# A change to a kernel

A Trainium2 kernel in Tile. Each change is traced through the code before it is run; then its result is given, and at the end why.

## The inputs

From the reference program:

~~~python
D_MODEL = 1024
BATCH = 1
SEQ = 1024
DEPTH = 2
HEAD_DIM = 64
HEADS_MLA = 4
HEADS_DIL = 8
HEADS_DSA = 4
D_MIX = (HEADS_MLA + HEADS_DIL + HEADS_DSA) * HEAD_DIM
Q_LORA = 256
KV_LORA = 128
MLA_NOPE = 64
MLA_ROPE = 32
MLA_V = HEAD_DIM
DIL_PAIRS = ((128, 1), (512, 4), (2048, 16))
IDX_HEADS = 8
IDX_DIM = 32
DSA_TOPK = 256
D_FF = 2816
CONV_WIDTH = 3
ROPE_THETA = 500000.0
ROT_FRAC = 4
BLOCK = 128
NORM_EPS = 1e-6
DIL_PAD = 16 * BLOCK
IN_SPLITS = (Q_LORA, KV_LORA, MLA_ROPE,
             3 * HEADS_DIL * HEAD_DIM,
             3 * HEADS_DSA * HEAD_DIM,
             IDX_HEADS * IDX_DIM, IDX_DIM, IDX_HEADS)
N_IN = sum(IN_SPLITS)
kernel_name = "hybrid_mla_dilated_dsa_convffn"
_drawn_inputs = setup_inputs
def setup_inputs(seed: int = 0) -> dict:
    key = jax.random.key(seed)
    ks = jax.random.split(key, 16)
    f32 = jnp.float32
    def nrm(k, shape, scale):
        return jax.random.normal(k, shape, f32) * scale
    def gain(k, shape):
        return 1.0 + 0.02 * jax.random.normal(k, shape, f32)
    L = DEPTH
    return {
        "x": nrm(ks[0], (BATCH, SEQ, D_MODEL), 1.0),
        "g_attn": gain(ks[1], (L, D_MODEL)),
        "w_in": nrm(ks[2], (L, D_MODEL, N_IN), D_MODEL ** -0.5),
        "g_q_lat": gain(ks[3], (L, Q_LORA)),
        "w_uq": nrm(ks[4], (L, Q_LORA, HEADS_MLA * (MLA_NOPE + MLA_ROPE)), Q_LORA ** -0.5),
        "g_kv_lat": gain(ks[5], (L, KV_LORA)),
        "w_ukv": nrm(ks[6], (L, KV_LORA, HEADS_MLA * (MLA_NOPE + MLA_V)), KV_LORA ** -0.5),
        "w_o": nrm(ks[7], (L, D_MIX, D_MODEL), D_MIX ** -0.5),
        "g_ffn": gain(ks[8], (L, D_MODEL)),
        "w_up": nrm(ks[9], (L, D_MODEL, 2 * D_FF), D_MODEL ** -0.5),
        "conv_w": nrm(ks[10], (L, CONV_WIDTH, 2 * D_FF), CONV_WIDTH ** -0.5),
        "conv_b": nrm(ks[11], (L, 2 * D_FF), 0.01),
        "w_down": nrm(ks[12], (L, D_FF, D_MODEL), D_FF ** -0.5),
        "g_final": gain(ks[13], (D_MODEL,)),
    }
def setup_inputs(seed=0):
    import zlib
    import numpy as np
    out = dict(_drawn_inputs(seed))
    spreads = {}
    factors = {'g_attn': 4.487, 'g_q_lat': 8.0, 'g_kv_lat': 8.0, 'conv_b': 5.083, 'g_final': 2.743}
    for name, (base, spread) in spreads.items():
        noise = np.random.default_rng([zlib.crc32(name.encode()), seed]).standard_normal(out[name].shape)
        drawn = base * np.exp(spread * noise) if base else spread * noise
        out[name] = __import__('jax').numpy.asarray(drawn.astype(out[name].dtype))
    for name, factor in factors.items():
        out[name] = (out[name] * factor).astype(out[name].dtype)
    return out
~~~

## The kernel

This version passes the check below. Parts that the changes do not touch are left out, as marked.

~~~python
# ... lines 1 to 4 stand in the diff
from concourse import mybir
from concourse.masks import make_identity
F32 = mybir.dt.float32
F32R = mybir.dt.float32r
BF16 = mybir.dt.bfloat16
I32 = mybir.dt.int32
I8 = mybir.dt.int8
AF = mybir.ActivationFunctionType
ALU = mybir.AluOpType
DEPTH = 2
S = 1024
D = 1024
P = 128
NT = S // P
KD = D // P
FF = 2816
NFF = FF // P
# ... lines 22 to 33 stand in the diff
    def __init__(self, ctx, tc, a):
        self.ctx, self.tc, self.nc, self.a = ctx, tc, tc.nc, a
        pool = lambda *x, **k: ctx.enter_context(tc.tile_pool(*x, **k))
# ... lines 37 to 43 stand in the diff
        make_identity(nc, self.ident)
        self.rt = self.cons.tile([P, NT, 56], F32, name="rt")
# ... lines 46 to 59 stand in the diff
        nc = self.nc
        ms = self.sm(n, name="ms")
        for c in range(n):
            nc.vector.tensor_scalar(ms[:, c:c + 1], ss[:, c:c + 1], 1.0 / dims[c], EPS,
                                    op0=ALU.mult, op1=ALU.add)
        rs = self.sm(n, name="rs")
        nc.gpsimd.tensor_tensor(rs, ms, self.mhalf[:, :n], op=ALU.pow)
        return rs
    def split(self, hi, lo, src, he, le):
        nc = self.nc
        if he == "act":
            nc.scalar.activation(hi, src, AF.Copy)
        elif he == "dve":
            nc.vector.tensor_copy(hi, src)
        else:
            nc.gpsimd.tensor_scalar(hi, src, 1.0, 0.0, op0=ALU.mult, op1=ALU.add)
        (nc.vector if le == "dve" else nc.gpsimd).tensor_tensor(lo, src, r32(hi), op=ALU.subtract)
    def rope(self, z, t, heads, width, off, half, tabs, pool, out2=None):
        nc = self.nc
        c0 = tabs
        cos = self.rt[:, t, c0:c0 + half]
        sin = self.rt[:, t, c0 + half:c0 + 2 * half]
# ... lines 82 to 88 stand in the diff
        nc.vector.tensor_tensor(z4[:, :, 1], ta[:, :, 1], tb[:, :, 0], op=ALU.add)
    def new_hT(self):
        return {}
    def hT_tile(self, hT, half, kg, part):
        key = (half, kg, part)
        if key not in hT:
            hT[key] = self.main.tile([P, 4, 512], F32R, name=f"hT{half}{kg}{part}", tag="hT", bufs=8)
        return hT[key]
    def norm_tile(self, xt, t, gbc, pool, hT, inplace=False):
        nc = self.nc
        junk = self.big()
        ss = self.sm(1, name="ss")
        nc.scalar.activation(junk, xt, AF.Square, accum_out=ss)
        rs = self.rstd(ss, 1, [D])
        xn = xt if inplace else pool.tile([P, D], F32, name="nrm", tag="t4")
        nc.vector.scalar_tensor_tensor(xn, xt, rs, gbc, op0=ALU.mult, op1=ALU.mult)
        if hT is None:
            return xn
        half, c = divmod(t, 4)
        for kg in range(2):
            ps = self.tr()
            for k in range(4):
                nc.tensor.transpose(ps[:, k * P:(k + 1) * P], xn[:, (kg * 4 + k) * P:(kg * 4 + k + 1) * P], self.ident)
            hi = self.hT_tile(hT, half, kg, 0)[:, :, c * P:(c + 1) * P]
            lo = self.hT_tile(hT, half, kg, 1)[:, :, c * P:(c + 1) * P]
            ps3 = ps.rearrange("p (k n) -> p k n", k=4)
            nc.scalar.activation(hi, ps3, AF.Copy)
            nc.vector.tensor_tensor(lo, ps3, r32(hi), op=ALU.subtract)
    def gain(self, src, pool, tag="t4", bufs=3):
        g = pool.tile([P, D], F32, name="gbc", tag=tag, bufs=bufs)
        self.nc.sync.dma_start(g, bass.AP(tensor=src.tensor, offset=src.offset, ap=[[0, P], [1, D]]))
        return g
    def load_split_in(self, l, segs, pool, engines):
        nc = self.nc
        w = sum(b - a for a, b in segs)
        hi = pool.tile([P, KD, 384], F32R, name="wih", tag="wih", bufs=2)
        lo = pool.tile([P, KD, 384], F32R, name="wil", tag="wil", bufs=2)
        src = self.a["w_in"][l].rearrange("(k p) n -> p k n", p=P)
        for kk in range(4):
            raw = self.main.tile([P, 2, 512], F32, name="raw", tag="raw", bufs=3)
            o = 0
# ... lines 130 to 136 stand in the diff
        hi, lo, w = wc
        half, c = divmod(t, 4)
        ps = self.acc()
        n = 0
        for k in range(KD):
            kg, kk = divmod(k, 4)
            hh = hT[half, kg, 0][:, kk, c * P:(c + 1) * P]
            hl = hT[half, kg, 1][:, kk, c * P:(c + 1) * P]
            for l_, r_ in ((hh, hi), (hh, lo), (hl, hi)):
                nc.tensor.matmul(ps[:, :w], l_, r_[:, k, :w], start=(n == 0), stop=(n == 3 * KD - 1))
                n += 1
        return ps
    def indexer(self, zi, sc, pool, keep, causal_diag):
# ... lines 150 to 161 left out
        yield
        wi = self.small.tile([P, NT, 8], F32, name="wi", tag="wi", bufs=1)
        nc.vector.tensor_scalar(wi, zi[:, :, 288:296], 1.0 / 16.0, None, op0=ALU.mult)
        def qprep(h):
            qi = pool.tile([P, 768], F32R, name="qi", tag="qi", bufs=2)
            qx = pool.tile([P, NT - 2, 2, 2, 32], F32R, name="qx", tag="t4")
            qin = zi[:, 2:, None, 32 * h:32 * h + 32].to_broadcast([P, NT - 2, 2, 32])
            nc.vector.tensor_copy(qx[:, :, 0], qin)
# ... lines 170 to 176 stand in the diff
            return qi
        qn = qprep(0)
        yield
        for h in range(8):
            qi, qn = qn, qprep(h + 1) if h < 7 else None
            yield
            for i in range(2, NT):
                wd = (i + 1) * P
                ps = self.big()
                for n0 in range(0, wd, 512):
                    n1 = min(wd, n0 + 512)
# ... lines 188 to 198 left out
        st = lambda name, n, dt: self.small.tile([P, n], dt, name=name, tag=name, bufs=1)
# ... lines 200 to 208 left out
        def count(i, out, thr, op):
            junk = keep.tile([P, S], I8, name="junkv", tag="junkv", bufs=1)
# ... lines 211 to 231 left out
        for c, i in enumerate(va):
            wd = (i + 1) * P
# ... lines 234 to 247 left out
        for i in range(2, NT):
            wd = (i + 1) * P
# ... lines 250 to 253 left out
            nc.vector.tensor_tensor_scan(pre[:, :wd], self.one.to_broadcast([P, wd]), e[:, :wd], 0.0,
                                         op0=ALU.mult, op1=ALU.add)
            yield
            nc.vector.scalar_tensor_tensor(e[:, :wd], pre[:, :wd], nd, e[:, :wd], op0=ALU.is_gt, op1=ALU.mult)
            lt = tmp[2]
            nc.vector.tensor_scalar(lt[:, :wd], sc[i], th, -NEG, op0=ALU.is_lt, op1=ALU.mult)
            nc.vector.scalar_tensor_tensor(sc[i], e[:, :wd], -NEG, lt[:, :wd], op0=ALU.mult, op1=ALU.add)
            yield
    def mla_tile(self, t, ps, kpe, up, pool, outs):
# ... lines 263 to 275 stand in the diff
        ch = pool.tile([P, 384], F32R, name="ch", tag="ch", bufs=2)
# ... lines 277 to 282 stand in the diff
            hh, hl = ch[:, k * P:(k + 1) * P], cl[:, k * P:(k + 1) * P]
            for l_, r_ in ((hh, uqh), (hh, uql), (hl, uqh)):
                nc.tensor.matmul(q[:, :384], l_, r_[:, k], start=(n == 0), stop=(n == 5))
                n += 1
        st = pool.tile([P, 4, P], F32, name="qst", tag="zst", bufs=3)
        nc.scalar.activation(st[:, :, 0:96], q[:, :384].rearrange("p (h e) -> p h e", h=4), AF.Copy, scale=-(96.0 ** -0.5))
        self.rope(st, t, 4, P, 64, 16, 0, pool)
        nc.vector.tensor_copy(st[:, :, 96:128], st[:, :, 64:96])
        nc.sync.dma_start(outs[0][:, t], st)
        kv = self.acc()
# ... lines 293 to 296 left out
        st = pool.tile([P, 4, P], F32, name="kst", tag="zst", bufs=3)
# ... lines 298 to 301 left out
        st = pool.tile([P, 4, 64], F32, name="vst", tag="zst", bufs=3)
        nc.scalar.activation(st, kv4[:, :, 64:], AF.Copy)
        nc.sync.dma_start(outs[2][:, t], st)
    def attn_prep(self, H, pool):
        nc = self.nc
        q, k, v = H["load"]()
        QA = pool.tile([P, S], F32R, name="QA", tag="QA", bufs=2)
        QB = pool.tile([P, S], F32R, name="QB", tag="QB", bufs=2)
        KS = pool.tile([P, S], F32R, name="KS", tag="KS", bufs=2)
        KL = None
        if H["mla"]:
            KL = pool.tile([64, S], F32R, name="KL", tag="kx", bufs=1)
        else:
            kx = pool.tile([P, NT, 2, 64], F32R, name="kx", tag="kx", bufs=1)
            nc.vector.tensor_copy(kx[:, :, 0], k)
            nc.gpsimd.tensor_tensor(kx[:, :, 1], k, r32(kx[:, :, 0]), op=ALU.subtract)
            k = r32(kx).rearrange("p t a b -> p t (a b)")
            qx = pool.tile([P, NT, 2, 64], F32, name="qx", tag="qx", bufs=1)
            nc.gpsimd.tensor_scalar(qx, q[:, :, None, :].to_broadcast([P, NT, 2, 64]), -0.125, 0.0,
                                    op0=ALU.mult, op1=ALU.add)
            q = qx.rearrange("p t a b -> p t (a b)")
        VS = pool.tile([P, NT, P], F32R, name="VS", tag="VS", bufs=2)
        H["ops"] = (QA, QB, KS, KL, VS)
        yield
        for g in range(2):
            cs = slice(g * 512, (g + 1) * 512)
            ps = self.tr()
            for c in range(4):
                nc.tensor.transpose(ps[:, c * P:(c + 1) * P], k[:, 4 * g + c], self.ident)
            nc.scalar.activation(KS[:, cs], ps, AF.Copy)
            if H["mla"]:
                nc.vector.tensor_tensor(KL[:, cs], ps[:64], r32(KS[:64, cs]), op=ALU.subtract)
                nc.vector.tensor_tensor(KS[96:, cs], ps[96:], r32(KS[96:, cs]), op=ALU.subtract)
            yield
            ps = self.tr()
            for c in range(4):
                nc.tensor.transpose(ps[:, c * P:(c + 1) * P], q[:, 4 * g + c], self.ident)
# ... lines 339 to 345 stand in the diff
        nc = self.nc
        QA, QB, KS, KL, _ = H["ops"]
# ... lines 348 to 364 stand in the diff
            nc.vector.reciprocal(rl, ls)
            nc.gpsimd.tensor_scalar(pt, pt, rl, 0.0, op0=ALU.mult, op1=ALU.add)
            H["pt"][i] = pt
            yield
    def attn_values(self, H, g, pool):
        nc = self.nc
        VS = H["ops"][4]
        pb, mix, Pt = H["pb"], H["mix"](), H["pt"]
        o = self.acc()
        nj = 4 * g + 4
        for j in range(nj):
            i0 = max(j, 4 * g)
            off = (i0 - 4 * g) * P
# ... lines 378 to 385 stand in the diff
            nc.tensor.matmul(o[:, off:], VS[:, j], pl[:, off:], start=False, stop=(j == nj - 1))
            yield
        tmp = pool.tile([64, 512], F32, name="otmp", tag="otmp", bufs=1)
        nc.scalar.activation(tmp, o[64:], AF.Copy)
        nc.vector.tensor_tensor(mix[g][pb:pb + 64], o[:64], tmp, op=ALU.add)
        if pb and g:
            H["fin"]()
        yield
    def layer(self, l, hT, sc_pool):
        nc, tc, a = self.nc, self.tc, self.a
        zD = {}
        for c in range(6):
            zD[c] = self.dram.tile([P, NT, 384], F32, name=f"z{l}_{c}")
        qD = self.dram.tile([P, NT, 4, P], F32, name=f"q{l}")
# ... lines 400 to 409 stand in the diff
                    x0[t] = pool.tile([P, D], F32, name="x0", tag="t4")
# ... lines 411 to 440 stand in the diff
                nc.sync.dma_start(g, bass.AP(tensor=s.tensor, offset=s.offset, ap=[[0, P], [1, n]]))
            bg = self.indexer(zi, sc, pool, sc_pool, diag)
            def step(n):
                for _ in range(n):
# ... lines 445 to 457 stand in the diff
                for t in range(NT):
                    ps = self.in_proj(hT, wc, t)
                    with tc.high_priority(HP):
                        st = pool.tile([P, 6, 64], F32, name="zst", tag="zst", bufs=3)
                        nc.scalar.activation(st.rearrange("p h e -> p (h e)"), ps[:, :384], AF.Copy)
                        if heads[c]:
                            self.rope(st[:, :heads[c]], t, heads[c], 64, 0, 8, 32, pool)
                        nc.sync.dma_start(zD[c][:, t], st.rearrange("p h e -> p (h e)"))
                    step(STEPS[1])
                wc = wn
# ... lines 468 to 474 stand in the diff
            nc.sync.dma_start(dil, a["dilmask"])
            def zload(col, name):
                c, o = divmod(col, 384)
                z = self.main.tile([P, NT, P], F32, name=name, tag="raw", bufs=3)
                nc.sync.dma_start(z, zD[c][:, :, o:o + P])
                return z
            def strip(m):
                return lambda i: m[:, S - (i + 1) * P:]
            def fin(kb, mix):
                kg, kk = divmod(kb, 4)
                for g in range(2):
                    hi = self.hT_tile(mixh, g, kg, 0)[:, kk]
                    lo = self.hT_tile(mixh, g, kg, 1)[:, kk]
                    nc.scalar.activation(hi, mix[g], AF.Copy)
                    nc.gpsimd.tensor_tensor(lo, mix[g], r32(hi), op=ALU.subtract)
            heads = []
            for kb in range(8):
                pair = {}
                def load(pair=pair, kb=kb, e=0):
                    if kb < 2:
                        if e == 0:
                            pair["v"] = self.main.tile([P, NT, 2, 64], F32, name="zv", tag="raw", bufs=3)
                            nc.sync.dma_start(pair["v"], vD[:, :, 2 * kb:2 * kb + 2])
                        kz = self.main.tile([P, NT, P], F32, name="zk", tag="raw", bufs=3)
                        nc.sync.dma_start(kz, kD[:, :, 2 * kb + e])
                        qz = self.main.tile([P, NT, P], F32, name="zq", tag="raw", bufs=3)
                        nc.sync.dma_start(qz, qD[:, :, 2 * kb + e])
                        return qz, kz, pair["v"][:, :, e]
                    if e == 0:
                        base, n, hp = (0, 4, kb - 2) if kb < 6 else (1536, 2, kb - 6)
                        pair["k"] = zload(base + (n + hp) * P, "zk")
                        pair["q"] = zload(base + hp * P, "zq")
                        pair["v"] = zload(base + (2 * n + hp) * P, "zv")
# ... lines 508 to 514 stand in the diff
                elif kb < 6:
                    mf = strip(dil)
                else:
                    mf = lambda i: strip(caus)(i) if i < 2 else sc[i]
                for e in range(2):
                    heads.append({"mla": kb < 2, "pb": 64 * e, "mask": mf, "pt": {}, "mix": getmix,
                                  "load": lambda load=load, e=e: load(e=e),
                                  "fin": lambda pair=pair, kb=kb: fin(kb, pair["mix"])})
            def weave(*gens):
                gens = list(gens)
                while gens:
                    for g_ in list(gens):
# ... lines 527 to 554 stand in the diff
            nc.sync.dma_start(craw[:, 0:3], a["conv_w"][l].rearrange("j (c p) -> c j p", p=P))
            nc.sync.dma_start(craw[:, 3], a["conv_b"][l].rearrange("(c p) -> c p", p=P))
            cps = self.tr()
# ... lines 558 to 563 left out
            hT = {}
# ... lines 565 to 567 left out
            for t in range(NT):
# ... lines 569 to 571 left out
                for n in range(2):
                    ps = self.acc()
                    i = 0
                    for k in range(KD):
                        kg, kk = divmod(k, 4)
# ... lines 577 to 583 left out
                    nc.vector.tensor_tensor(xs, ps, xs, op=ALU.add)
                x.append(xt)
                if t >= 4:
                    norm(t - 4)
            for t in range(4, NT):
                norm(t)
            up_src = a["w_up"][l].rearrange("(k p) n -> p k n", p=P)
            def up(ch):
                raw = self.main.tile([P, 2, 512], F32, name="raw", tag="raw", bufs=3)
# ... lines 593 to 599 stand in the diff
                ps = self.big()
                for half in range(2):
                    o = ps[:, half * 512:(half + 1) * 512]
                    i = 0
                    for k in range(KD):
                        kg, kk = divmod(k, 4)
                        hh, hl = hT[half, kg, 0][:, kk], hT[half, kg, 1][:, kk]
                        for l_, r_ in ((hi[:, k], hh), (hi[:, k], hl), (lo[:, k], hh)):
                            nc.tensor.matmul(o, l_, r_, start=(i == 0), stop=(i == 3 * KD - 1))
                            i += 1
                y = pool.tile([P, S], F32, name="y", tag="t4")
                nc.scalar.activation(y, ps, AF.Identity, bias=cw[:, 3, ch:ch + 1], scale=cw[:, 2, ch:ch + 1])
                nc.vector.scalar_tensor_tensor(y[:, 1:], ps[:, :S - 1], cw[:, 1, ch:ch + 1], y[:, 1:],
                                               op0=ALU.mult, op1=ALU.add)
# ... lines 614 to 639 stand in the diff
                        ps = self.acc()
                        i = 0
                        for (ah, al), (wh, wl) in zip(acts, wds):
                            ts_, ns = slice(t * P, (t + 1) * P), slice(n * 512, (n + 1) * 512)
                            for l_, r_ in ((ah[:, ts_], wh[:, ns]), (ah[:, ts_], wl[:, ns]), (al[:, ts_], wh[:, ns])):
                                nc.tensor.matmul(ps, l_, r_, start=(i == 0), stop=(i == 3 * G - 1))
                                i += 1
# ... lines 647 to 658 stand in the diff
        xprev = [a["x"][t * P:(t + 1) * P, :] for t in range(NT)]
        for l in range(DEPTH):
            xspill = [self.dram.tile([P, D], F32, name=f"xs{l}_{t}") for t in range(NT)] if l < DEPTH - 1 else None
            with tc.tile_pool(name=f"sc_{l}", bufs=1, reuse_waits="tile") as sc_pool:
                mixh = self.layer(l, hT, sc_pool)
            hT = {}
            self.ffn(l, mixh, xprev, xspill, hT)
            xprev = xspill
def consts():
    th = np.float32(500000.0)
    cols = []
# ... lines 670 to 676 left out
    causal = np.where(d >= 0, 0.0, -NEG).astype(np.float32)
# ... lines 678 to 701 left out
~~~

## The check

Each version is built for the chip and then run in the instruction-level simulator with its race detector on. The run must end, and the outputs must be finite and agree with the reference within bounds. A version can fail by a data race, a semaphore race, a deadlock, NaN or inf, wrong values, a read of memory that it has not written, or a refusal by the build. The simulator fills memory that was never written with NaN and refuses most reads of bytes that still belong to an earlier tile. Tile gives a tile its slot at its first write; tiles of one tag take their slots in the order in which the code first writes them, while other ready work may be reordered; a deadlock over slots is found when the kernel is built.

## Change 1, to the kernel above

~~~diff
--- before.py
+++ after.py
@@ -1,4 +1,4 @@
-from contextlib import ExitStack
+from contextlib import ExitStack, contextmanager
 import numpy as np
 import concourse.bass as bass
 import concourse.tile as tile
@@ -22,12 +22,72 @@
 NEG = -3.0e38
 TOPK = 256
 EPS = 1e-6
-NB = 4
-HP = 500
+B2 = (5, 0)
+SB = 3
+MXB = 2
+PHB = 3
+W4 = 12
+LAG = (2, 1)
+GROUPS = (2, 4, 4, 4, 4, 4)
+LASTE = "dve"
+PP, AP, AA = ("pool", "pool"), ("act", "pool"), ("act", "alt")
+WAE, WBE, UE = AA, AP, AP
+WCE = (AA,) + (PP,) * 5
+HP = 20
 HPN = 100
-STEPS = (4, 8)
+LAG0 = 1
+ORD = 1
+QSEP = True
+B1 = (3, 2)
+STEPS = (5, 8)
 ACT_TK = (2, 4, 7)
-PTB = (2, 2, 2, 2, 1, 1, 1, 1)
+def plan0(n, go, chain, SC, VA, PR):
+    go(PR(0))
+    for h in range(n + 1):
+        go(SC(h, 0))
+        go(VA(h - 1, 1))
+        go(PR(h + 1))
+        go(SC(h, 1))
+        go(VA(h, 0))
+def plan1(n, go, chain, SC, VA, PR):
+    go(PR(0))
+    for h in range(n + 1):
+        go(SC(h, 0), VA(h - 1, 1))
+        go(PR(h + 1))
+        go(SC(h, 1), VA(h, 0))
+def plan2(n, go, chain, SC, VA, PR):
+    go(PR(0))
+    for h in range(n + 1):
+        go(SC(h, 0), VA(h - 1, 1), PR(h + 1))
+        go(SC(h, 1), VA(h, 0))
+def plan3(n, go, chain, SC, VA, PR):
+    go(PR(0))
+    for h in range(n + 1):
+        go(SC(h, 0), VA(h - 1, 1))
+        go(SC(h, 1), VA(h, 0), PR(h + 1))
+def plan4(n, go, chain, SC, VA, PR):
+    go(PR(0))
+    go(SC(0, 0))
+    for h in range(n):
+        go(chain(SC(h, 1), SC(h + 1, 0)), chain(VA(h, 0), VA(h, 1)), PR(h + 1))
+def plan5(n, go, chain, SC, VA, PR):
+    go(PR(0))
+    go(chain(SC(0, 0), SC(0, 1)), PR(1))
+    for h in range(n):
+        go(chain(SC(h + 1, 0), SC(h + 1, 1)), chain(VA(h, 0), VA(h, 1)), PR(h + 2))
+def plan6(n, go, chain, SC, VA, PR):
+    go(PR(0))
+    go(SC(0, 0))
+    go(SC(0, 1))
+    go(PR(1))
+    for h in range(n):
+        go(SC(h + 1, 0))
+        go(VA(h, 0))
+        go(SC(h + 1, 1))
+        go(VA(h, 1))
+        go(PR(h + 2))
+PLAN = plan5
+PTB = (2,) * 8
 def r32(ap):
     return ap.bitcast(F32)
 class Trunk:
@@ -37,7 +97,7 @@
         self.cons = pool(name="cons", bufs=1)
         self.main = pool(name="main", bufs=1)
         self.small = pool(name="small", bufs=1)
-        self.psum = pool(name="psum", bufs=1, space=bass.MemoryType.PSUM)
+        self.nps = 0
         self.dram = pool(name="dram", bufs=1, space=bass.MemoryType.DRAM)
         nc = self.nc
         self.ident = self.cons.tile([P, P], F32, name="ident")
@@ -46,14 +106,24 @@
         nc.sync.dma_start(self.rt, a["rope"].rearrange("(t p) c -> p t c", p=P))
         self.one = self.cons.tile([P, 1], F32, name="one")
         nc.vector.memset(self.one, 1.0)
+        self.mone = self.cons.tile([P, 1], F32, name="mone")
+        nc.vector.memset(self.mone, -1.0)
         self.mhalf = self.cons.tile([P, 2], F32, name="mhalf")
         nc.vector.memset(self.mhalf, -0.5)
+    @contextmanager
+    def banks(self, nb, nbig):
+        self.nps += 1
+        if nb == 8:
+            nbig = 0
+        with self.tc.tile_pool(name=f"psum{self.nps}", bufs=1, space=bass.MemoryType.PSUM, reuse_waits="tile") as p:
+            self.psum, self.nb, self.nbig = p, nb, nbig
+            yield
     def acc(self):
-        return self.psum.tile([P, 512], F32, name="acc", tag="b", bufs=NB)
+        return self.psum.tile([P, 512], F32, name="acc", tag="b", bufs=self.nb)
     def tr(self):
-        return self.psum.tile([P, 512], F32, name="tr", tag="b", bufs=NB)
+        return self.psum.tile([P, 512], F32, name="tr", tag="b", bufs=self.nb)
     def big(self):
-        return self.psum.tile([P, 1024], F32, name="big", tag="big", bufs=2)
+        return self.psum.tile([P, 1024], F32, name="big", tag="big", bufs=self.nbig)
     def sm(self, n=1, dt=F32, name="sm"):
         return self.small.tile([P, n], dt, name=name, tag=f"{name}{n}", bufs=6)
     def rstd(self, ss, n, dims):
@@ -82,7 +152,7 @@
         z4 = z[:, :, off:off + 2 * half].rearrange("p h (a b) -> p h a b", a=2)
         sh = [P, heads, 2, half]
         ta = pool.tile(sh, F32, name="rope_a", tag="ra", bufs=2)
-        tb = pool.tile(sh, F32, name="rope_b", tag="rb", bufs=2)
+        tb = pool.tile(sh, F32, name="rope_b", tag="rb", bufs=1)
         nc.vector.tensor_tensor(ta, z4, cos[:, None, None, :].to_broadcast(sh), op=ALU.mult)
         nc.vector.tensor_tensor(tb, z4, sin[:, None, None, :].to_broadcast(sh), op=ALU.mult)
         nc.vector.tensor_tensor(z4[:, :, 0], ta[:, :, 0], tb[:, :, 1], op=ALU.subtract)
@@ -130,7 +200,9 @@
             for a, b in segs:
                 nc.sync.dma_start(raw[:, :, o:o + b - a], src[:, 2 * kk:2 * kk + 2, a:b])
                 o += b - a
-            self.split(hi[:, 2 * kk:2 * kk + 2, :w], lo[:, 2 * kk:2 * kk + 2, :w], raw[:, :, :w], *engines)
+            he, le = engines
+            self.split(hi[:, 2 * kk:2 * kk + 2, :w], lo[:, 2 * kk:2 * kk + 2, :w], raw[:, :, :w], he,
+                       ('dve', 'pool')[kk % 2] if le == "alt" else le)
         return hi, lo, w
     def in_proj(self, hT, wc, t):
         nc = self.nc
@@ -170,7 +242,7 @@
             nc.gpsimd.tensor_tensor(qx[:, :, 1], qin, r32(qx[:, :, 0]), op=ALU.subtract)
             qx = r32(qx).rearrange("p t a b c -> p t (a b c)")
             for g in range(2):
-                ps = self.tr()
+                ps = self.psum.tile([P, 512], F32, name="qt", tag="q", bufs=1) if QSEP else self.tr()
                 for c in range(3):
                     nc.tensor.transpose(ps[:, c * P:(c + 1) * P], qx[:, 3 * g + c], self.ident)
                 nc.scalar.activation(qi[:, g * 384:(g + 1) * 384], ps[:, :384], AF.Copy)
@@ -263,13 +335,13 @@
         nc = self.nc
         uqh, uql, ukh, ukl, gq, gkv = up
         ss = self.sm(2, name="ss2")
-        junk = pool.tile([P, 256], BF16, name="junk", tag="junk", bufs=1)
-        nc.scalar.activation(junk, ps[:, 0:256], AF.Square, accum_out=ss[:, 0:1])
-        nc.scalar.activation(junk[:, :128], ps[:, 256:384], AF.Square, accum_out=ss[:, 1:2])
+        cn = pool.tile([P, 384], F32, name="cn", tag="cn", bufs=2)
+        nc.scalar.activation(cn[:, :256], ps[:, 0:256], AF.Square, accum_out=ss[:, 0:1])
+        nc.scalar.activation(cn[:, 256:], ps[:, 256:384], AF.Square, accum_out=ss[:, 1:2])
         rs = self.rstd(ss, 2, [256, 128])
-        cn = pool.tile([P, 384], F32, name="cn", tag="cn", bufs=1)
         nc.vector.scalar_tensor_tensor(cn[:, :256], ps[:, :256], rs[:, 0:1], gq, op0=ALU.mult, op1=ALU.mult)
         nc.vector.scalar_tensor_tensor(cn[:, 256:], ps[:, 256:384], rs[:, 1:2], gkv, op0=ALU.mult, op1=ALU.mult)
+        yield
         pt = self.tr()
         for k in range(3):
             nc.tensor.transpose(pt[:, k * P:(k + 1) * P], cn[:, k * P:(k + 1) * P], self.ident)
@@ -277,6 +349,7 @@
         cl = pool.tile([P, 384], F32R, name="cl", tag="cl", bufs=2)
         nc.scalar.activation(ch, pt[:, :384], AF.Copy)
         nc.vector.tensor_tensor(cl, pt[:, :384], r32(ch), op=ALU.subtract)
+        yield
         q = self.acc()
         n = 0
         for k in range(2):
@@ -339,7 +412,7 @@
             nc.scalar.activation(QA[:, cs], ps, AF.Copy)
             nc.vector.tensor_tensor(QB[:, cs], ps, r32(QA[:, cs]), op=ALU.subtract)
             yield
-        nc.vector.tensor_copy(VS[:, :, 0:64], v)
+        nc.gpsimd.tensor_copy(VS[:, :, 0:64], v)
         nc.gpsimd.tensor_tensor(VS[:, :, 64:], v, r32(VS[:, :, 0:64]), op=ALU.subtract)
         yield
     def attn_scores(self, H, g, pool):
@@ -348,17 +421,19 @@
         for i in range(4 * g, 4 * g + 4):
             wd = (i + 1) * P
             qs = slice(i * P, (i + 1) * P)
-            ps = self.big()
+            pt = pool.tile([P, wd], F32, name=f"pt{i}", tag=f"pt{i}", bufs=PTB[i])
+            nm = -NEG
             for n0 in range(0, wd, 512):
                 n1 = min(wd, n0 + 512)
-                nc.tensor.matmul(ps[:, n0:n1], QA[:, qs], KS[:, n0:n1], start=True, stop=False)
+                w_ = n1 - n0
+                ps = self.psum.tile([P, 512], F32, name='s', tag='s', bufs=SB)
+                nc.tensor.matmul(ps[:, :w_], QA[:, qs], KS[:, n0:n1], start=True, stop=False)
                 if KL is not None:
-                    nc.tensor.matmul(ps[:, n0:n1], QA[:64, qs], KL[:, n0:n1], start=False, stop=False)
-                nc.tensor.matmul(ps[:, n0:n1], QB[:, qs], KS[:, n0:n1], start=False, stop=True)
-            pt = pool.tile([P, wd], F32, name=f"pt{i}", tag=f"pt{i}", bufs=PTB[i])
-            nm = self.sm(1, name="nm")
-            nc.vector.tensor_tensor_reduce(pt, ps[:, :wd], H["mask"](i), op0=ALU.add, op1=ALU.min,
-                                           scale=1.0, scalar=-NEG, accum_out=nm)
+                    nc.tensor.matmul(ps[:, :w_], QA[:64, qs], KL[:, n0:n1], start=False, stop=False)
+                nc.tensor.matmul(ps[:, :w_], QB[:, qs], KS[:, n0:n1], start=False, stop=True)
+                prev, nm = nm, self.sm(1, name="nm")
+                nc.vector.tensor_tensor_reduce(pt[:, n0:n1], ps[:, :w_], H["mask"](i)[:, n0:n1], op0=ALU.add, op1=ALU.min,
+                                               scale=1.0, scalar=prev, accum_out=nm)
             ls = self.sm(1, name="ls")
             nc.scalar.activation(pt, pt, AF.Exp, bias=nm, scale=-1.0, accum_out=ls)
             rl = self.sm(1, name="rl")
@@ -378,8 +453,8 @@
             ps = self.tr()
             for i in range(i0, 4 * g + 4):
                 nc.tensor.transpose(ps[:, (i - 4 * g) * P:(i - 4 * g + 1) * P], Pt[i][:, j * P:(j + 1) * P], self.ident)
-            ph = pool.tile([P, 512], F32R, name="ph", tag="ph", bufs=3)
-            pl = pool.tile([P, 512], F32R, name="pl", tag="pl", bufs=3)
+            ph = pool.tile([P, 512], F32R, name="ph", tag="ph", bufs=PHB)
+            pl = pool.tile([P, 512], F32R, name="pl", tag="pl", bufs=PHB)
             nc.scalar.activation(ph[:, off:], ps[:, off:], AF.Copy)
             nc.vector.tensor_tensor(pl[:, off:], ps[:, off:], r32(ph[:, off:]), op=ALU.subtract)
             nc.tensor.matmul(o[:, off:], VS[:, j], ph[:, off:], start=(j == 0), stop=False)
@@ -400,10 +475,7 @@
         kD = self.dram.tile([P, NT, 4, P], F32, name=f"k{l}")
         vD = self.dram.tile([P, NT, 4, 64], F32, name=f"v{l}")
         sc = {i: sc_pool.tile([P, (i + 1) * P], F32, name=f"sc{i}", tag=f"sc{i}") for i in range(2, NT)}
-        with tc.tile_pool(name=f"p1_{l}", bufs=3, reuse_waits="tile") as pool:
-            diag = pool.tile([P, P], F32, name="diag", tag="diag", bufs=1)
-            nc.sync.dma_start(diag, a["causal"][:, S - P:S])
-            nc.vector.tensor_scalar(diag, diag, -1.0 / 3.0, None, op0=ALU.mult)
+        with tc.tile_pool(name=f"p1_{l}", bufs=3, reuse_waits="tile") as pool, self.banks(*B1):
             if l == 0:
                 x0 = {}
                 def xload(t):
@@ -411,30 +483,37 @@
                     nc.sync.dma_start(x0[t], a["x"][t * P:(t + 1) * P, :])
                 xload(0)
                 g0 = self.gain(a["g_attn"][0], pool, "ki", 1)
-            wA = self.load_split_in(l, [(2720, 3016), (384, 416)], pool, ("pool", "pool"))
-            if l == 0:
-                for t in range(NT):
-                    if t:
-                        xload(t)
-                    self.norm_tile(x0[t], t, g0, pool, hT, inplace=True)
-            wB = self.load_split_in(l, [(0, 384)], pool, ("pool", "pool"))
+                xload(1)
+            wA = self.load_split_in(l, [(2720, 3016), (384, 416)], pool, WAE)
             zi = pool.tile([P, NT, 328], F32, name="zi", tag="zi", bufs=1)
-            for t in range(NT):
+            def proj_a(t):
                 ps = self.in_proj(hT, wA, t)
                 z = zi[:, t]
                 nc.scalar.activation(z, ps[:, :328], AF.Copy)
                 self.rope(z[:, 0:288].rearrange("p (h e) -> p h e", h=9), t, 9, 32, 0, 4, 48, pool)
                 self.rope(z[:, 296:328].rearrange("p (h e) -> p h e", h=1), t, 1, 32, 0, 16, 0, pool)
+            lag = LAG0 if l == 0 else 0
+            for t in range(NT + lag):
+                if l == 0 and t < NT:
+                    if t > 1:
+                        xload(t)
+                    self.norm_tile(x0[t], t, g0, pool, hT, inplace=True)
+                if t >= lag:
+                    proj_a(t - lag)
+            wB = self.load_split_in(l, [(0, 384)], pool, WBE)
+            diag = pool.tile([P, P], F32, name="diag", tag="diag", bufs=1)
+            nc.sync.dma_start(diag, a["causal"][:, S - P:S])
+            nc.vector.tensor_scalar(diag, diag, -1.0 / 3.0, None, op0=ALU.mult)
             uraw = self.main.tile([P, 2, 512], F32, name="raw", tag="raw", bufs=3)
             nc.sync.dma_start(uraw[:, :, :384], a["w_uq"][l].rearrange("(k p) n -> p k n", p=P))
             uqh = pool.tile([P, 2, 384], F32R, name="uqh", bufs=1)
             uql = pool.tile([P, 2, 384], F32R, name="uql", bufs=1)
-            self.split(uqh, uql, uraw[:, :, :384], "pool", "pool")
+            self.split(uqh, uql, uraw[:, :, :384], *UE)
             kraw = self.main.tile([P, 2, 512], F32, name="raw", tag="raw", bufs=3)
             nc.sync.dma_start(kraw[:, 0], a["w_ukv"][l])
             ukh = pool.tile([P, 512], F32R, name="ukh", bufs=1)
             ukl = pool.tile([P, 512], F32R, name="ukl", bufs=1)
-            self.split(ukh, ukl, kraw[:, 0], "pool", "pool")
+            self.split(ukh, ukl, kraw[:, 0], *UE)
             gq = pool.tile([P, 256], F32, name="gq", bufs=1)
             gkv = pool.tile([P, 128], F32, name="gkv", bufs=1)
             for g, s, n in ((gq, a["g_q_lat"][l], 256), (gkv, a["g_kv_lat"][l], 128)):
@@ -445,13 +524,16 @@
                     next(bg, None)
             heads = (6, 6, 4, 0, 6, 2)
             cols = [416 + 384 * i for i in range(4)] + [1952, 2336]
-            load_c = lambda c: self.load_split_in(l, [(cols[c], cols[c] + 384)], pool, ("pool", "pool"))
+            load_c = lambda c: self.load_split_in(l, [(cols[c], cols[c] + 384)], pool, WCE[c])
             wc = load_c(0)
-            nxt = self.in_proj(hT, wB, 0)
-            for t in range(NT):
-                ps, nxt = nxt, self.in_proj(hT, wB, t + 1) if t + 1 < NT else None
+            mla = []
+            for t in range(NT + 2):
+                if t < NT:
+                    mla.append(self.mla_tile(t, self.in_proj(hT, wB, t), zi[:, t, 296:328], (uqh, uql, ukh, ukl, gq, gkv),
+                                             pool, (qD, kD, vD)))
                 with tc.high_priority(HP):
-                    self.mla_tile(t, ps, zi[:, t, 296:328], (uqh, uql, ukh, ukl, gq, gkv), pool, (qD, kD, vD))
+                    for g in mla[max(0, t - 2):t + 1][::ORD]:
+                        next(g, None)
                 step(STEPS[0])
             for c in range(6):
                 wn = load_c(c + 1) if c < 5 else None
@@ -468,7 +550,7 @@
             for _ in bg:
                 pass
         mixh = {}
-        with tc.tile_pool(name=f"p2_{l}", bufs=1, reuse_waits="tile") as pool:
+        with tc.tile_pool(name=f"p2_{l}", bufs=1, reuse_waits="tile") as pool, self.banks(*B2):
             caus = pool.tile([P, S], F32, name="caus")
             nc.sync.dma_start(caus, a["causal"])
             dil = pool.tile([P, S], F32, name="dil")
@@ -508,7 +590,7 @@
                     return (pair[x][:, :, 64 * e:64 * e + 64] for x in "qkv")
                 def getmix(pair=pair):
                     if "mix" not in pair:
-                        pair["mix"] = [pool.tile([P, 512], F32, name="mix", tag="mix", bufs=4) for _ in range(2)]
+                        pair["mix"] = [pool.tile([P, 512], F32, name="mix", tag="mix", bufs=MXB) for _ in range(2)]
                     return pair["mix"]
                 if kb < 2:
                     mf = strip(caus)
@@ -527,28 +609,37 @@
                         if next(g_, 0) == 0:
                             gens.remove(g_)
             n = len(heads)
-            weave(self.attn_prep(heads[0], pool))
-            for h in range(n + 1):
-                if h < n:
-                    weave(self.attn_scores(heads[h], 0, pool))
-                if h:
-                    weave(self.attn_values(heads[h - 1], 1, pool))
-                if h + 1 < n:
-                    weave(self.attn_prep(heads[h + 1], pool))
-                if h < n:
-                    weave(self.attn_scores(heads[h], 1, pool))
-                    weave(self.attn_values(heads[h], 0, pool))
+            def prop(*gens):
+                st = [[0.0, 1.0 / m, g_] for m, g_ in gens]
+                while st:
+                    e = min(st, key=lambda e_: e_[0] + e_[1] / 2)
+                    if next(e[2], 0) == 0:
+                        st.remove(e)
+                    e[0] += e[1]
+            SC = lambda h, g: (4, self.attn_scores(heads[h], g, pool)) if h < n else None
+            VA = lambda h, g: (4 * g + 5, self.attn_values(heads[h], g, pool)) if 0 <= h < n else None
+            PR = lambda h: (6, self.attn_prep(heads[h], pool)) if h < n else None
+            def chain(*items):
+                items = [i for i in items if i]
+                def gen():
+                    for i in items:
+                        yield from i[1]
+                return (sum(i[0] for i in items), gen()) if items else None
+            def go(*items):
+                prop(*[i for i in items if i])
+            PLAN(n, go, chain, SC, VA, PR)
         return mixh
     def ffn(self, l, mixh, xprev, xspill, hT_next):
         nc, tc, a = self.nc, self.tc, self.a
-        with tc.tile_pool(name=f"p3_{l}", bufs=3, reuse_waits="tile") as pool:
-            wu = lambda name: pool.tile([P, KD, P], F32R, name=name, tag="w4", bufs=16)
+        with tc.tile_pool(name=f"p3_{l}", bufs=3, reuse_waits="tile") as pool, self.banks(4, 2):
+            wu = lambda name: pool.tile([P, KD, P], F32R, name=name, tag="w4", bufs=W4)
+            au = lambda name: pool.tile([P, KD, P], F32R, name=name, tag="act", bufs=20 - W4)
             wow = {}
             for k in range(KD):
                 raw = self.main.tile([P, 2, 512], F32, name="raw", tag="raw", bufs=3)
                 r = raw.rearrange("p a b -> p (a b)")
                 nc.sync.dma_start(r, a["w_o"][l, k * P:(k + 1) * P, :])
-                hi, lo = wu("woh"), wu("wol")
+                hi, lo = (wu("woh"), wu("wol")) if 2 * k < W4 - 1 else (au("woh"), au("wol"))
                 self.split(hi.rearrange("p a b -> p (a b)"), lo.rearrange("p a b -> p (a b)"), r, "act", "dve" if k % 2 else "pool")
                 wow[k] = (hi.rearrange("p a b -> p (a b)"), lo.rearrange("p a b -> p (a b)"))
             craw = pool.tile([44, 4, P], F32, name="craw", tag="t4")
@@ -593,7 +684,7 @@
                 r = raw.rearrange("p a (b c) -> p (a b) c", c=P)
                 nc.sync.dma_start(r, up_src[:, :, ch * P:(ch + 1) * P])
                 if ch in (0, NFF):
-                    hi, lo = (pool.tile([P, KD, P], F32R, name="up0", tag="act", bufs=4) for _ in range(2))
+                    hi, lo = au("uph"), au("upl")
                 else:
                     hi, lo = wu("uph"), wu("upl")
                 self.split(hi, lo, r, "act", "pool")
@@ -614,26 +705,37 @@
                 nc.vector.scalar_tensor_tensor(y[:, 2:], ps[:, :S - 2], cw[:, 0, ch:ch + 1], y[:, 2:],
                                                op0=ALU.mult, op1=ALU.add)
                 return y
-            G = 2
             last = None
-            for p0 in range(0, NFF, G):
+            def tail(t):
+                if l == DEPTH - 1:
+                    xn = self.norm_tile(x[t], t, last, pool, None)
+                    nc.sync.dma_start(a["out"][t * P:(t + 1) * P, :], xn)
+                else:
+                    self.norm_tile(x[t], t, last, pool, hT_next)
+            def down_w(p_):
+                raw = self.main.tile([P, 2, 512], F32, name="raw", tag="raw", bufs=3)
+                r = raw.rearrange("p a b -> p (a b)")
+                nc.sync.dma_start(r, a["w_down"][l, p_ * P:(p_ + 1) * P, :])
+                hi, lo = (w.rearrange("p a b -> p (a b)") for w in (wu("wdh"), wu("wdl")))
+                self.split(hi, lo, r, "act", "pool")
+                return hi, lo
+            p0 = 0
+            for G in GROUPS:
+                final = p0 + G == NFF
                 acts, wds = [], []
                 for p_ in range(p0, p0 + G):
                     yg = up(p_)
                     nc.scalar.activation(yg, yg, AF.Silu)
                     yu = up(NFF + p_)
                     nc.vector.tensor_tensor(yu, yg, yu, op=ALU.mult)
-                    ah = pool.tile([P, S], F32R, name="ah", tag="act", bufs=2 * G)
-                    al = pool.tile([P, S], F32R, name="al", tag="act", bufs=2 * G)
-                    self.split(ah, al, yu, "act", "pool")
+                    ah, al = (w.rearrange("p a b -> p (a b)") for w in (au("ah"), au("al")))
+                    self.split(ah, al, yu, "act", LASTE if final and p_ == NFF - 1 else "pool")
                     acts.append((ah, al))
-                    raw = self.main.tile([P, 2, 512], F32, name="raw", tag="raw", bufs=3)
-                    r = raw.rearrange("p a b -> p (a b)")
-                    nc.sync.dma_start(r, a["w_down"][l, p_ * P:(p_ + 1) * P, :])
-                    hi, lo = (w.rearrange("p a b -> p (a b)") for w in (wu("wdh"), wu("wdl")))
-                    self.split(hi, lo, r, "act", "pool")
-                    wds.append((hi, lo))
-                if p0 + G == NFF:
+                    if not final:
+                        wds.append(down_w(p_))
+                if final:
+                    wds = [down_w(p_) for p_ in range(p0, p0 + G)]
+                if final:
                     last = self.gain(a["g_final"] if l == DEPTH - 1 else a["g_attn"][l + 1], pool)
                 for t in range(NT):
                     for n in range(2):
@@ -647,12 +749,13 @@
                         xs = x[t][:, n * 512:(n + 1) * 512]
                         nc.vector.tensor_tensor(xs, ps, xs, op=ALU.add)
                     if last is not None:
-                        if l == DEPTH - 1:
-                            xn = self.norm_tile(x[t], t, last, pool, None)
-                            nc.sync.dma_start(a["out"][t * P:(t + 1) * P, :], xn)
-                        else:
+                        if l < DEPTH - 1:
                             nc.sync.dma_start(xspill[t], x[t])
-                            self.norm_tile(x[t], t, last, pool, hT_next)
+                        if t >= LAG[l]:
+                            tail(t - LAG[l])
+                p0 += G
+            for t in range(NT - LAG[l], NT):
+                tail(t)
     def run(self):
         nc, tc, a = self.nc, self.tc, self.a
         hT = {}
~~~

### Trace

1. The hunks, in order.
- Imports and constants: `B1`, `B2`, `SB`, `MXB`, `W4`, `GROUPS`, seven plans, `PLAN = plan5`, `PTB` all 2.
- `__init__`: the single PSUM pool becomes `banks(nb, nbig)`, opened per phase; `mone` is added.
- `rope`: tag `rb` goes 2→1.
- `load_split_in`: the low part may alternate dve/pool.
- `qprep`: its own PSUM tag `q`.
- `mla_tile`: a generator with two yields; `junk` is dropped, `cn` goes 1→2.
- `attn_prep`: the V copy moves to gpsimd.
- `attn_scores`: one-bank tag `s`, with a chained minimum.
- `attn_values`: `PHB` = 3, unchanged in value.
- Phase 1: norm and `proj_a` interleaved, `diag` moved, MLA loop staggered.
- Phase 2: `mix` 4→2, proportional interleaving.
- FFN: `w4` 12, `act` 8, groups, delayed `tail`.

2. PSUM banks, eight of 2 KiB.
- Phase 1, `B1 = (3, 2)`: `b` 3, `big` 2×2 = 4, `q` 1, which makes 8.
- Phase 2, `B2 = (5, 0)`: `b` 5 and `s` 3, which makes 8. Does anything there still call `big()`? `attn_scores` no longer does; prep and values call `tr` and `acc`. No.
- FFN, `self.banks(4, 2)`: 4 + 4 = 8.

The matmul output `ps[:, :w_]` has `w_` ≤ 512, one bank, as the Trainium skill's PSUM page requires. `bg` is drained by `for _ in bg` inside the phase 1 `with`.

3. MLA stagger. The loop is `range(NT + 2)` over `mla[max(0, t - 2):t + 1][::ORD]`, with ORD = 1.
- t=0: generator 0, stage 1.
- t=1: generator 0 stage 2, generator 1 stage 1.
- t=2: generator 0 stage 3, 1 stage 2, 2 stage 1.
- t=8: slice [6:9] holds 6 and 7, at stages 3 and 2.
- t=9: slice [7:10] holds 7, at stage 3.

Every generator ends. On `b` (3 slots) trip t first-writes ps_t, q and kv of t−2, then pt of t−1. Can pt starve while ps_t is held? q is freed by its copy into `st`, which needs none of the later tiles, so pt gets that slot. ps_t is then freed by the stage 1 reads. `cn` has two slots: generator t−1 reads its tile in stage 2 before generator t writes. `ch` and `cl` are likewise read in stage 3 before the next stage 2 in code. `cn` as the Square scratch is fully overwritten by the two `scalar_tensor_tensor` lines; Tile orders those writes. No cycle.

4. Interleaved norm and projection. For l=0, lag 1: t=0 norm only; t=1 norm 1 and `proj_a(0)`; t=8 `proj_a(7)` only. Tiles 0 and 1 are loaded early and `if t > 1: xload(t)` loads the rest, so each is loaded once. For l=1 the lag is 0 and `hT` comes from the earlier FFN. `diag` is still written before `self.indexer(...)` receives it.

5. Phase 1 space, bytes per partition. Visible pool tags: t4 12288, ki at least 4096, wih and wil 49152, zi 10496, qi 6144, ra 1024, rb 512, uqh/uql 6144, ukh/ukl 4096, gq/gkv 1536, cn 3072, ch/cl 6144, zst 6144, diag 512: 111360. `main`: hT 65536 and raw 12288, 77824. `sc`: 16896, and `junkv` 1024. Constants about 2400, `small` about 2300 with 32-byte padding. The sum is about 211800, against about 208 KiB = 212992. This is tight, and lines 150 to 161 and 200 to 208 are left out, so tiles there cannot be added. The net change is cn +1536, junk −512, rb −512, mone +32: +544. The visible total stays below the limit, but this does not close fully.

6. Phase 2 space. caus and dil 8192; QA, QB, KS, VS 32768; kx and qx 8192; pt 36×512×2 = 36864; ph and pl 12288; otmp 2048; mix 4096: 104448. caus and dil 8192; QA, QB, KS, VS 32768; kx and qx 8192; pt 36×512×2 = 36864; ph and pl 12288; otmp 2048; mix 4096: 104448. With 77824, 17920 and about 4700 the visible total is about 204900, some 8 KB under the limit.

7. `plan5` and two-slot tags. Round h runs SC(h+1), VA(h) and PR(h+2) together. QA, QB and KS hold h+1 and h+2; SC(h) ended a round earlier. `pt` holds h and h+1. VS needs three: h is read, h+1 is ready, h+2 is written in PR's sixth step. Can that write block VA(h)? VS_{h+2} waits for the last matmul of VA(h). VA(h) uses `Pt` normalised in an earlier round and `ph`/`pl` made by ACT and DVE. Nothing VA(h) needs comes from VS_{h+2}, so it is a delay and no cycle.

8. Tag `kx`, `bufs=1`. KL_{h+2} is traced among the steps of SC(h+1), which still reads KL_{h+1}. It must wait for SC(h+1) to end. While it waits, PR's two KS `tr` tiles can hold two of five `b` slots; VA(h) has three. SC(h+1) uses only `s`, `pt` and small tiles, so it finishes. A write without a slot is not ready, and other ready work may pass it on DVE. At h=2, kx_4 waits for SC(3) in the same way. No ring forms.

9. `mix` with 2 slots. The order is VA(h,0), VA(h,1), VA(h+1,0), VA(h+1,1), then `fin`; the next pair's first write follows. Two tiles per pair suffice. The gpsimd subtraction in `fin` precedes that write in code.

10. Weights in `prop`. SC yields 4, VA 4g+5, PR 1+4+1 = 6. `next(e[2], 0) == 0` is true only at exhaustion, since a bare yield gives None. `if h < n` covers SC(16), PR(16) and PR(17), and `go` drops None.

11. Chained minimum. For i=7: chunk 0 has seed 3e38 and chunk 1 has seed `prev`, a [P, 1] tile. Each call has a fresh `nm`, and `prev` is written by the preceding reduction, an order Tile waits for. The mask slice `[:, n0:n1]` fits width `wd`. One PSUM input only. The VectorE pages allow [P, 1] scalar operands; the Trainium skill does not say whether this reduction's seed may be one, so some build risk remains.

12. `nc.gpsimd.tensor_copy(VS[:, :, 0:64], v)`: SBUF to SBUF, so no PSUM rule applies. The next gpsimd line subtracts `r32(VS[:, :, 0:64])`, so the low part follows whatever rounding the copy makes.

13. FFN. `2 * k < 11` puts k=0..5 in `w4` (12 tiles) and k=6,7 in `act` (4). `up(0)` and `up(22)` take the other four `act` slots. ah0 waits for the w_o products, which are earlier. GROUPS sums to 22. A group of 4 holds 8 `act` and 8 `w4`, leaving 4 for `up`; the next group's activations follow the down products that free them. `wds` in the final group are made before `zip(acts, wds)`. `tail` runs 0..5 then 6,7 for l=0, 0..6 then 7 for l=1, each after its residual add.

14. No fault is established. The riskiest new access is KL_{h+2} in one `kx` slot during SC(h+1); the separate line `tag='s', bufs=SB` lets the scores finish. Remaining doubt is a build refusal, over phase 1 space or the seed operand. The forecast is that the version passes.

Verdict before the run: it passes the check (chance of passing: 76 in 100).

### Result

The version passed the check.

## Why change 1 passed

A near version deadlocked:

~~~text
DeadlockException: Deadlock detected!
Tile acc_8700 (needed by I-8701, InstMatmult from kernel.py::656) is waiting for a slot of tag 'b' of pool 'psum3' (bufs=4); all of that tag's slots are held by acc_8592, acc_8618, acc_8646, acc_8672.
Tile woh_8574 (needed by I-8576, InstActivation from kernel.py::134) is waiting for a slot of tag 'w4' of pool 'p3_0' (bufs=14); all of that tag's slots are held by woh_8532, woh_8538, woh_8544, woh_8550, woh_8556, woh_8562, woh_8568, wol_8533, wol_8539, wol_8545, wol_8551, wol_8557, wol_8563, wol_8569.
[cut]
~~~

From that version to this one (the hunks that bear on the fault; 9 others are left out):

~~~diff
--- before.py
+++ after.py
@@ -27,11 +27,18 @@
 MXB = 2
 PHB = 3
+W4 = 12
 LAG = (2, 1)
-GROUPS = (2,) * 9 + (4,)
+GROUPS = (2, 4, 4, 4, 4, 4)
 LASTE = "dve"
-WAE = ("pool", "pool")
-HP = 500
+PP, AP, AA = ("pool", "pool"), ("act", "pool"), ("act", "alt")
+WAE, WBE, UE = AA, AP, AP
+WCE = (AA,) + (PP,) * 5
+HP = 20
 HPN = 100
-STEPS = (4, 8)
+LAG0 = 1
+ORD = 1
+QSEP = True
+B1 = (3, 2)
+STEPS = (5, 8)
 ACT_TK = (2, 4, 7)
 def plan0(n, go, chain, SC, VA, PR):
@@ -618,5 +633,6 @@
         nc, tc, a = self.nc, self.tc, self.a
         with tc.tile_pool(name=f"p3_{l}", bufs=3, reuse_waits="tile") as pool, self.banks(4, 2):
-            wu = lambda name: pool.tile([P, KD, P], F32R, name=name, tag="w4", bufs=14)
+            wu = lambda name: pool.tile([P, KD, P], F32R, name=name, tag="w4", bufs=W4)
+            au = lambda name: pool.tile([P, KD, P], F32R, name=name, tag="act", bufs=20 - W4)
             wow = {}
             for k in range(KD):
@@ -624,5 +640,5 @@
                 r = raw.rearrange("p a b -> p (a b)")
                 nc.sync.dma_start(r, a["w_o"][l, k * P:(k + 1) * P, :])
-                hi, lo = wu("woh"), wu("wol")
+                hi, lo = (wu("woh"), wu("wol")) if 2 * k < W4 - 1 else (au("woh"), au("wol"))
                 self.split(hi.rearrange("p a b -> p (a b)"), lo.rearrange("p a b -> p (a b)"), r, "act", "dve" if k % 2 else "pool")
                 wow[k] = (hi.rearrange("p a b -> p (a b)"), lo.rearrange("p a b -> p (a b)"))
@@ -669,5 +685,5 @@
                 nc.sync.dma_start(r, up_src[:, :, ch * P:(ch + 1) * P])
                 if ch in (0, NFF):
-                    hi, lo = (pool.tile([P, KD, P], F32R, name="up0", tag="act", bufs=6) for _ in range(2))
+                    hi, lo = au("uph"), au("upl")
                 else:
                     hi, lo = wu("uph"), wu("upl")
@@ -713,8 +729,5 @@
                     yu = up(NFF + p_)
                     nc.vector.tensor_tensor(yu, yg, yu, op=ALU.mult)
-                    if True:
-                        ah, al = (pool.tile([P, S], F32R, name="ah", tag="act", bufs=6) for _ in range(2))
-                    else:
-                        ah, al = (w.rearrange("p a b -> p (a b)") for w in (wu("ah2"), wu("al2")))
+                    ah, al = (w.rearrange("p a b -> p (a b)") for w in (au("ah"), au("al")))
                     self.split(ah, al, yu, "act", LASTE if final and p_ == NFF - 1 else "pool")
                     acts.append((ah, al))
~~~

The easiest place to break was the `w_o` load in `ffn`. Its loop over `KD` = 8 makes a high and a low tile per k. All 16 must be live together: every output tile accumulates over all k, and every later one reads the weights again.

The near version took them all from `wu` with `bufs=14`. The message lists seven `woh` and seven `wol` tiles holding every slot, and `woh_8574`, the eighth, waiting. Four `acc` tiles hold tag `b`, most likely accumulations that cannot finish without k=7, and `acc_8700` waits behind them. No held weight can be released.

Here `if 2 * k < W4 - 1 else (au("woh"), au("wol"))` compares with 11. So k=0..5 fill the 12 `w4` slots and k=6,7 take 4 of the 8 `act` slots. The first ups, `if ch in (0, NFF)`, also use `au` and fit the other 4. The first `ah` can wait, since the products it follows need nothing from it. In the kernel before this change `bufs=16` on `w4` gave the room.

The rule, from the code and the message: tiles needed at once by one accumulation cannot exceed the slots of the tag they come from.

On a chip. No chip run of this version is shown, and a pass in the simulator leaves that open.

The trace in hindsight. The forecast was right. Step 13 decided it: 12 tiles in `w4`, 4 in `act`, the other four for the first two ups, and the group count of 8 + 8. It did not spell out that all 16 `w_o` tiles must be live together. The visible space totals of steps 5 and 6, the bank sums and the yield counts recount correctly.

The pass settles step 5's open space doubt, which rested on left-out lines, and step 11's doubt that the build might refuse the `scalar=prev` operand. The slot arguments of steps 3, 7 and 8 agree with the pass. Step 13's "w_o products" rest partly on left-out matmul lines.

To carry over. When a change shrinks a tag's `bufs`, count the tiles that one accumulation, and the reuse of its weights, needs live at once, and check that any overflow sent to another tag fits beside that tag's next users.
